# A change to a kernel

A Trainium2 kernel in raw Bass. Each change is traced through the code before it is run; then its result is given, and at the end why.

## The inputs

From the reference program:

~~~python
D_MODEL = 1024
BATCH = 1
SEQ = 128
DEPTH = 2
DEC_BATCH = 1
DEC_SEQ = 256
PAST_LEN = 128
GRID_W = 64
N_MIXERS = 2
N_RWKV_LAYERS = (DEPTH + 1) // 2
N_NA_LAYERS = DEPTH // 2
HEAD_DIM = 64
N_HEADS = D_MODEL // HEAD_DIM
DECAY_LORA = 64
ICLR_LORA = 64
GATE_LORA = 128
WIN_ROWS = 8
WIN_COLS = 16
N_GROUPS = 4
EXPERTS_PER_GROUP = 4
N_EXPERTS = N_GROUPS * EXPERTS_PER_GROUP
TOP_K_IN_GROUP = 2
D_EXPERT = 256
N_MOD = 6
NORM_EPS = 1e-6
GN_EPS = 64e-5
ATTN_BLOCK = 128
kernel_name = 'bidir_rwkv7_natten_hmoe_step'
~~~

The reference program's inputs, by name, type and shape:

~~~text
x_prompt: float32 [1, 128, 1024]
x_sample: float32 [1, 256, 1024]
c: float32 [1, 1024]
state_rwkv: float32 [1, 1, 2, 16, 64, 64]
cache_na_k: float32 [1, 1, 128, 16, 64]
cache_na_v: float32 [1, 1, 128, 16, 64]
c_ctx: float32 [1024]
norm_mix: float32 [2, 1024]
norm_ffn: float32 [2, 1024]
ada_w: float32 [2, 1024, 6144]
ada_b: float32 [2, 6144]
rwkv_mu: float32 [1, 6, 1024]
rwkv_w_r: float32 [1, 1024, 1024]
rwkv_w_k: float32 [1, 1024, 1024]
rwkv_w_v: float32 [1, 1024, 1024]
rwkv_w_o: float32 [1, 1024, 1024]
rwkv_w0: float32 [1, 2, 1024]
rwkv_w1: float32 [1, 2, 1024, 64]
rwkv_w2: float32 [1, 2, 64, 1024]
rwkv_a0: float32 [1, 2, 1024]
rwkv_a1: float32 [1, 2, 1024, 64]
rwkv_a2: float32 [1, 2, 64, 1024]
rwkv_g1: float32 [1, 1024, 128]
rwkv_g2: float32 [1, 128, 1024]
rwkv_k_k: float32 [1, 1024]
rwkv_k_a: float32 [1, 1024]
rwkv_r_k: float32 [1, 16, 64]
rwkv_lnx_g: float32 [1, 1024]
rwkv_lnx_b: float32 [1, 1024]
na_w_qkv: float32 [1, 1024, 3072]
na_w_o: float32 [1, 1024, 1024]
na_rpb: float32 [1, 16, 15, 31]
moe_w_grp: float32 [2, 1024, 4]
moe_b_grp: float32 [2, 4]
moe_w_exp: float32 [2, 1024, 16]
moe_b_exp: float32 [2, 16]
moe_w1: float32 [2, 16, 1024, 256]
moe_w3: float32 [2, 16, 1024, 256]
moe_w2: float32 [2, 16, 256, 1024]
final_norm: float32 [1024]
~~~

## The kernel

This version passes the check below. Parts that the changes do not touch are left out, as marked.

~~~python
from contextlib import ExitStack
import numpy as np
import concourse.bass as bass
from concourse import mybir
F32 = mybir.dt.float32
BF16 = mybir.dt.bfloat16
I32 = mybir.dt.int32
ALU = mybir.AluOpType
ACT = mybir.ActivationFunctionType
AX = mybir.AxisListType
P = 128
D = 1024
DC = D // P
CTX, LAT = 128, 256
T = CTX + LAT
NT = T // P
H, HD = 16, 64
NS = 6
PIECE = 2048
NE, DE = 16, 256
# ... lines 21 to 32 left out
GRID, ROWS = 64, LAT // 64
# ... lines 34 to 43 left out
    same = (s[:, None] // HD) == (s[None, :] // HD)
# ... lines 45 to 59 left out
    earlier = s[:, None] < s[None, :]
# ... lines 61 to 102 left out
        self.ident = sb("ident", [P, P])
# ... lines 104 to 112 left out
        self.s0t = sb("s0t", [P, 2, DC, HD])
# ... lines 114 to 126 left out
        self.psum = ctx.enter_context(nc.psum_tensor("psum", [P, 8, 512], F32))
# ... lines 128 to 136 left out
    def sem(self, name):
        self.phase_sems.append(self.nc.alloc_semaphore(name=name))
        return self.phase_sems[-1]
# ... lines 140 to 195 left out
    slot, before = n % NS, n - NS
# ... lines 197 to 199 left out
        sem, value = k.used[before]
# ... lines 201 to 218 left out
def phase_inputs(k):
    nc, a = k.nc, k.a
    consts_in, vec_in, x_in = k.sem("consts_in"), k.sem("vec_in"), k.sem("x_in")
    vec_t, vec_ok, x_t, x_half = k.sem("vec_t"), k.sem("vec_ok"), k.sem("x_t"), k.sem("x_half")
    sig_c = k.sem("sig_c")
    rows = [k.ws[0:n, 128 * i:128 * i + 128] for i, n in enumerate((128, 48, 96))]
# ... lines 225 to 231 left out
    def _(block):
        @block.sync
        def _(sp):
            sp.dma_start(k.ident[:], a["c_ident"]).then_inc(consts_in, 16)
# ... lines 236 to 242 left out
        def _(act):
# ... lines 244 to 254 left out
            nc.scalar.copy(x3[:, 4:8, :], k.psum[:, 4:8, 0:T]).then_inc(x_half, 1)
# ... lines 256 to 262 left out
        def _(pe):
# ... lines 264 to 271 left out
            pe.wait_ge(x_in, 32)
# ... lines 273 to 307 left out
        at = self.SQ
# ... lines 309 to 323 left out
    def mean_of_total(self, pe, sums=DC - 1):
# ... lines 325 to 353 left out
        at = self.mod_at + DC
# ... lines 355 to 375 left out
def phase_ada(k):
# ... lines 377 to 380 left out
    rows = k.ws[:, 0:512]
# ... lines 382 to 385 left out
    def _(block):
        @block.tensor
        def _(pe):
# ... lines 389 to 405 left out
            for t in range(4):
                last = nc.tensor.transpose(k.psum[:, 1, P * t:P * t + P], rows[:, P * t:P * t + P], k.ident[:])
# ... lines 408 to 412 left out
        def _(act):
# ... lines 414 to 418 left out
            nc.scalar.copy(rows, k.psum[:, 0, :]).then_inc(copied, 1)
# ... lines 420 to 439 left out
def phase_rwkv_project(k):
    nc = k.nc
    first = k.taken
# ... lines 443 to 449 stand in the diff
    FREE = [0, 0, 0, 8, 9, 11]
# ... lines 451 to 453 left out
    zeros, zero_ok, zero_out = k.slab[:, S_NKK, 0:512], k.sem("zero_ok"), k.sem("zero_out")
# ... lines 455 to 475 stand in the diff
        @block.tensor
# ... lines 477 to 525 left out
        def _(sp):
# ... lines 527 to 530 left out
            for i, name in enumerate(("rwkv_w2", "rwkv_a2")):
                sp.dma_start(k.slab[:, S_Y, D * i:D * i + D], k.a[name][0].rearrange("d r n -> (d r) n")).then_inc(lora_in, 16)
# ... lines 533 to 539 stand in the diff
            nc.gpsimd.tensor_copy(k.level[:].rearrange("p d l t -> p (d l t)"), masks[:, 4 * P:4 * P + 2 * len(LEVELS) * HD]).then_inc(masks_ok, 1)
            nc.gpsimd.tensor_copy(k.lower[:], masks[0:64, 4 * P + 2 * len(LEVELS) * HD:]).then_inc(masks_ok, 1)
        @block.scalar
        def _(act):
# ... lines 544 to 550 left out
            act.dma_start(masks[:, 4 * P:4 * P + 2 * len(LEVELS) * HD], k.a["c_level"]).then_inc(masks_in, 16)
            act.dma_start(masks[:, 4 * P + 2 * len(LEVELS) * HD:], k.a["c_lower"]).then_inc(masks_in, 16)
# ... lines 553 to 555 left out
            for d in range(2):
                act.dma_start(k.ws[0:HD, STATE[d]:STATE[d] + D].rearrange("i (h j) -> i h j", h=H),
# ... lines 558 to 567 left out
            for c in range(DC):
                act.wait_ge(proj, c + 1)
                nc.scalar.copy(r3[:, c, :], bank(c)[:, 0:T]).then_inc(read_out, 1)
# ... lines 571 to 575 left out
            nc.scalar.copy(t2, bank(DC + 1)[:, 0:T]).then_inc(read_out, 1)
# ... lines 577 to 580 left out
            for c in range(DC):
                act.wait_ge(proj, o + 1)
                nc.scalar.copy(k3[:, c, :], bank(o)[:, 0:T]).then_inc(read_out, 1)
                o += 1
            for j in range(4):
                for n in range(NT):
                    act.wait_ge(proj, o + 1)
                    nc.scalar.copy(v3[:, n, 256 * j:256 * j + 256], bank(o)[:, 0:256]).then_inc(read_out, 1)
# ... lines 589 to 592 left out
STATE = (2048, 6912)
ADA = [(0, j) for j in range(4, 12)] + [(1, j) for j in range(12)]
ADA_SLOTS = (5, 0, 1, 2)
def load_ada(k, eng, i):
    n, half = divmod(i, 2)
    layer, j = ADA[n]
    src = k.a["ada_w"][layer].rearrange("(c p) n -> p c n", p=P)[:, 4 * half:4 * half + 4, 512 * j:512 * j + 512]
    eng.dma_start(k.ring[:, ADA_SLOTS[i % 4], :].rearrange("p (c n) -> p c n", c=4), src).then_inc(k.ada_in[i % 4], 16)
def phase_scan(k):
# ... lines 602 to 604 left out
    def pair(name):
        return [k.sem(f"scan_{name}{d}") for d in range(2)]
    exp_ar, exp_kb, exp_rest, staged, rate_ok, first_ok, tmp_ok, rest_ok = (pair(n) for n in ("exp_ar", "exp_kb", "exp_rest", "staged", "rate_ok", "first_ok", "tmp_ok", "rest_ok"))
    a_done, a_ok, t_done, t_ok, x_done, x_ok, xt_done, xt_ok = (
        pair(n) for n in ("a_done", "a_ok", "t_done", "t_ok", "x_done", "x_ok", "xt_done", "xt_ok"))
    r_done, r_ok, u_done, u_ok, y_done, y_ok = (pair(n) for n in ("r_done", "r_ok", "u_done", "u_ok", "y_done", "y_ok"))
    half_done, half_ok, late_done, u_all = (pair(n) for n in ("half_done", "half_ok", "late_done", "u_all"))
    khat_ok, kt_done, kt_ok, s_done, s_copied, s_out, s_step, s_ok = (
        pair(n) for n in ("khat_ok", "kt_done", "kt_ok", "s_done", "s_copied", "s_out", "s_step", "s_ok"))
    band_done, band_ok, band_out, x_in = (pair(n) for n in ("band_done", "band_ok", "band_out", "x_in"))
    small_in, solved, z_ok, z_out = (k.sem("scan_" + n) for n in ("small_in", "solved", "z_ok", "z_out"))
    LV = len(LEVELS)
    TILE = [(0, 0), (1, 2), (2, 1)]
    SPREAD = [(c, e) for c in range(2) for e in range(2)]
    def at(step, q, per, local):
        return q * per + (4 * per * step + local)
    ROUNDS = [(step, q) for step in range(3) for q in range(4)]
    LAST = ROUNDS[-1]
    def place(r, d):
        return ROUNDS[r][1], TILE[ROUNDS[r][0]][d], r % 2
    ada_mul, ada_ok, sel_done, sel_ok, mod_ok = (k.sem("scan_" + n) for n in ("ada_mul", "ada_ok", "sel_done", "sel_ok", "mod_ok"))
    MOD_PAIRS = len(ADA) // 2
    z_done, z_read, scanned, mid_ok, centred = (pair(n) for n in ("z_done", "z_read", "scanned", "mid_ok", "centred"))
    kk_scaled, kk_ready, kk_squared, kk_summed, kk_floored, kk_rooted, kk_inverse, cast_done, nkk_ok, state_turned, state_ok, edges_ok, edge_zero = (
        k.sem("scan_" + n) for n in ("kk_scaled", "kk_ready", "kk_squared", "kk_summed", "kk_floored", "kk_rooted", "kk_inverse", "cast_done",
                                     "nkk_ok", "state_turned", "state_ok", "edges_ok", "edge_zero"))
    BATCH = [(0, 2), (2, DC)]
    CENTRES = [(0, 2), (2, 4), (4, DC)]
    Z = [(kind, c) for lo, hi in BATCH for kind in range(2) for c in range(lo, hi)]
    rate_in = [k.ws[:, RATES_T + T * i:RATES_T + T * i + T] for i in range(2)]
    lora = k.slab[:, S_Y, 0:2 * D]
# ... lines 636 to 638 left out
    state = [k.ws[0:HD, at:at + D] for at in STATE]
    k3, kk, sq = k.act3(S_K), k.act3(S_NKK), k.act3(S_AF)
    sums = k.psum[:, 1, T:T + 48]
    def z_bank(d, i):
        return k.psum[:, 4 * d + 3 * (i % 2), 0:T]
    def norms_of(v, b):
        return v[:, 6 * BATCH[b][0]:6 * BATCH[b][1]]
    class Dir:
        def __init__(self, d):
            w = k.ws[:, WORDS * d:WORDS * (d + 1)]
            lent = k.ring[:, 3 + d, :]
            self.ars, self.kbs = [], []
            for x in (w, lent):
                self.ars.append(x[:, 0:512].rearrange("p (c g t) -> p c g t", c=2, g=2))
                self.kbs.append(x[:, 512:1024].rearrange("p (g c t) -> p g c t", g=2, c=2))
# ... lines 654 to 666 left out
            self.band = lent[:, 1280:1536].rearrange("p (u n) -> p u n", u=4)
# ... lines 668 to 674 left out
            self.late = slice(64, 128) if d == 0 else slice(0, 64)
            self.early = slice(0, 64) if d == 0 else slice(64, 128)
            spots = k.a["bands"][d].rearrange("(u n) -> u n", u=4)
# ... lines 678 to 682 left out
    D2 = [Dir(0), Dir(1)]
# ... lines 684 to 687 left out
    band_blocks = (k.a["bands"].rearrange("d (b n) -> (d b) n", n=1040)[:, 0:1024]
                   .rearrange("b (i n) -> b i n", i=16)[:, :, 0:16])
    @k.block()
    def _(block):
        @block.tensor
# ... lines 693 to 698 stand in the diff
                    last.then_inc(xt_done[d], 1)
            def pairs(b, odd, g, done):
                for c in range(2):
                    for e in range(2):
                        rows = slice(64 * e, 64 * e + 64)
                        out = k.psum[:, b.bank + 2 * (1 - g) + e, 256 * c:256 * c + 256]
                        last = nc.tensor.matmul(out.rearrange("p (g t) -> p g t", g=2), b.kbs[odd][rows, g, c, :],
                                                b.ars[odd][rows, c, :, :], start=True, stop=True)
# ... lines 707 to 727 stand in the diff
                    for half in range(2):
                        i = 2 * n + half
                        pe.wait_ge(k.ada_in[i % 4], 16 * (i // 4 + 1))
                        w = k.ring[:, ADA_SLOTS[i % 4], :].rearrange("p (c n) -> p c n", c=4)
                        for c in range(4):
                            last = nc.tensor.matmul(k.psum[32 * c:32 * c + 32, 2, :], k.silu_c[:, 4 * half + c, to_rows], w[:, c, :],
                                                    start=i % 4 == 0, stop=i % 4 == 3)
                        last.then_inc(ada_mul, 1)
            def select(m):
                pe.wait_ge(ada_ok, m + 1)
# ... lines 738 to 741 left out
            def rates_in(lo, hi):
                for i in range(lo, hi):
# ... lines 744 to 747 left out
                    for d in range(2):
                        rows = slice(HD * d, HD * d + HD)
                        nc.tensor.matmul(z_bank(d, i), lora[rows, D * kind + c * P:D * kind + c * P + P], rate_in[kind][rows, :],
                                         start=True, stop=True).then_inc(z_done[d], 1)
            def sum_squares(lo, hi):
                for c in range(lo, hi):
# ... lines 754 to 758 left out
            def casts(lo, hi):
                for c in range(lo, hi):
                    if c >= 2:
                        pe.wait_ge(nkk_ok, c - 1)
                    for n in range(NT):
                        for e in range(2):
                            at = 6 * c + 2 * n + e
                            last = nc.tensor.matmul(k.psum[HD * e:HD * e + HD, (1, 5)[c % 2], P * n:P * n + P],
                                                    inverse[:, at:at + 1].to_broadcast([P, HD]), k.ident[:], start=True, stop=True)
# ... lines 768 to 770 left out
            rates_in(2, 6)
            pe.wait_ge(kk_floored, 1)
            sum_squares(2, 4)
            pe.wait_ge(kk_inverse, 1)
            casts(0, 2)
            bands(0)
            pe.wait_ge(nkk_ok, 1)
            sum_squares(4, 7)
# ... lines 779 to 785 stand in the diff
            rates_in(12, 14)
            casts(4, 6)
            rates_in(14, 16)
            casts(6, DC)
# ... lines 790 to 801 stand in the diff
                r = 4 * step + q
                for d, b in enumerate(D2):
                    pe.wait_ge(rest_ok[d], 2 * r + 2)
                    pe.wait_ge(y_ok[d], 2 * r + 2)
                    if 1 <= r <= 4:
# ... lines 807 to 819 stand in the diff
                        if i == 0:
                            pe.wait_ge(x_in[d], 32 * r + 32)
                            pe.wait_ge(a_ok[d], 4 * r + 2)
# ... lines 823 to 828 left out
                    for d, b in enumerate(D2):
                        pe.wait_ge(t_ok[d], LV * r + i + 1)
                        if i:
                            pe.wait_ge(xt_ok[d], LV * r + i)
                        for u in range(4):
# ... lines 834 to 842 stand in the diff
                        pe.wait_ge(khat_ok[d], 2 * r + 2)
                        for g in range(2):
                            for c in range(2):
                                last = nc.tensor.transpose(k.psum[:, b.bank + 3, P * (2 * g + c):P * (2 * g + c) + P],
                                                           b.kbs[odd][:, g, c, :], k.ident[:])
# ... lines 848 to 851 left out
                if step:
                    for d, b in enumerate(D2):
                        for c, e in SPREAD:
                            rows = slice(64 * e, 64 * e + 64)
                            nc.tensor.matmul(k.psum[:, b.bank + e, 64 * c:64 * c + 64], b.ars[odd][rows, c, 0, :], b.s0[rows, c, :],
# ... lines 857 to 868 left out
                def y_values(d):
# ... lines 870 to 872 left out
                    for c, e in SPREAD:
                        rows = slice(64 * e, 64 * e + 64)
                        nc.tensor.matmul(k.psum[rows, b.bank + 3 * e, P * c:P * c + P], b.v[:, c, e, :], b.ak[:, e, c, 1, :],
                                         start=c == 0, stop=False)
                def y_state(d):
                    b = D2[d]
                    for c, e in SPREAD:
                        rows = slice(64 * e, 64 * e + 64)
                        nc.tensor.matmul(k.psum[rows, b.bank + 3 * e, P * c:P * c + P], b.s0[rows, c, :], b.ars[odd][rows, c, 1, :],
# ... lines 882 to 904 left out
                for d, b in enumerate(D2):
                    pe.wait_ge(u_all[d], r + 1)
                    if step < 2:
                        for source in range(2):
                            for c, e in SPREAD:
                                out = k.psum[64 * e:64 * e + 64, b.bank + 1, 64 * c:64 * c + 64]
                                key = b.kt[:, source, c, 64 * e:64 * e + 64]
                                val = (b.v[:, c, e, :], b.u[:, 2 * e + c, :])[source]
                                w, x = (val, key) if step == 0 else (key, val)
                                last = nc.tensor.matmul(out, w, x, start=source == 0 and c == 0, stop=source == 1 and c == 1)
                        last.then_inc(s_done[d], 1)
                for d, b in enumerate(D2):
                    for c, e in SPREAD:
                        rows = slice(64 * e, 64 * e + 64)
                        out = k.psum[rows, b.bank + 3 * e, P * c:P * c + P]
                        last = nc.tensor.matmul(out, b.u[:, 2 * e + c, :], b.ab[:, e, c, 1, :], start=False, stop=c == 1)
                    last.then_inc(y_done[d], 1)
# ... lines 922 to 928 stand in the diff
            def exps(d, q, n, odd, which):
                b = D2[d]
                inc, exc = (b.p[:, bass.ds(2 * q, 2), bass.ds(n, 1), lo:lo + P].squeeze(2) for lo in (1, 0))
                ar, kb = b.ars[odd], b.kbs[odd]
                ins = (exc, inc, inc) if d == 0 else (inc, exc, exc)
                for i in which:
                    dst, sign = ((ar[:, :, 0, :], -1), (ar[:, :, 1, :], -1), (kb[:, 0, :, :], 1))[i]
# ... lines 936 to 944 stand in the diff
            def mod_copy(m):
                layer, j = ADA[2 * m]
                act.wait_ge(sel_done, m + 1)
                nc.scalar.copy(k.mod[:, 48 * layer + 4 * j:48 * layer + 4 * j + 8, :].rearrange("p (b t) s -> p b t s", b=2),
                               k.psum[:, 2, 0:16].rearrange("p (t b s) -> p b t s", t=4, b=2)).then_inc(sel_ok, 1)
            def sigmoids(lo, hi):
                for i in range(lo, hi):
# ... lines 952 to 965 left out
            for d in range(2):
                act.wait_ge(centred[d], 1)
                exps(d, *place(0, d), (0, 2))
            for d in range(2):
                exps(d, *place(0, d), (1,))
            sigmoids(4, 5)
            band_copy(0)
            sigmoids(5, 10)
# ... lines 974 to 986 stand in the diff
                r = 4 * step + q
                if (step, q) != LAST:
                    for d in range(2):
                        if r:
                            act.wait_ge(y_done[d], r)
                        exps(d, *place(r + 1, d), (1,))
# ... lines 993 to 996 left out
                for i, l in enumerate(LEVELS):
                    for d, b in enumerate(D2):
                        act.wait_ge(xt_done[d], LV * r + i + 1)
                        nc.scalar.copy(b.halves(b.xt, l)[:, :, :, 1 - d, :],
                                       b.halves(k.psum[:, b.bank + 2, :].rearrange("p (u t) -> p u t", u=4), l)[:, :, :, 1 - d, :]).then_inc(xt_ok[d], 1)
                if step < 2:
                    for d, b in enumerate(D2):
                        act.wait_ge(kt_done[d], r + 1)
                        nc.scalar.copy(b.kt.rearrange("p g c f -> p (g c f)"), k.psum[:, b.bank + 3, :]).then_inc(kt_ok[d], 1)
                for d, b in enumerate(D2):
                    act.wait_ge(r_done[d], r + 1)
                    nc.scalar.copy(b.r.rearrange("p (e c) n -> p e (c n)", e=2), k.psum[:, b.bank:b.bank + 2, 0:P]).then_inc(r_ok[d], 1)
                    if r + 2 < len(ROUNDS):
                        exps(d, *place(r + 2, d), (0,))
                for d, b in enumerate(D2):
                    act.wait_ge(u_done[d], r + 1)
                    nc.scalar.copy(b.u.rearrange("p u n -> p (u n)"), k.psum[:, b.bank + 2, 0:256]).then_inc(u_ok[d], 1)
                    if r + 2 < len(ROUNDS):
                        exps(d, *place(r + 2, d), (2,))
                if step == 0:
                    for d, b in enumerate(D2):
# ... lines 1018 to 1020 left out
                        nc.scalar.copy(b.s_ctx.rearrange("p c n -> p (c n)"), k.psum[:, b.bank + 1, 0:P]).then_inc(s_copied[d], 1)
                if r + 2 < len(ROUNDS):
                    band_copy(r + 2)
        @block.vector
        def _(dve):
            def scaled_ar(d, r):
                q, n, odd = place(r, d)
                ar = D2[d].ars[odd]
                nkk = k.act3(S_NKK)[:, bass.ds(2 * q, 2), bass.ds(P * n, P)]
                dve.wait_ge(exp_ar[d], r + 1)
                nc.vector.tensor_tensor(ar[:, :, 0, :], ar[:, :, 0, :], nkk, ALU.mult).then_inc(first_ok[d], 1)
            def scaled_kb(d, r):
                b = D2[d]
                kb = b.kbs[r % 2]
                dve.wait_ge(exp_kb[d], r + 1)
                dve.wait_ge(rate_ok[d], r + 1)
                nc.vector.scalar_tensor_tensor(kb[:, 1, :, :], b.rate, -1.0, kb[:, 0, :, :], ALU.mult, ALU.mult).then_inc(first_ok[d], 1)
            def scaled_rest(d, q, n, odd, r):
                b = D2[d]
                ar, kb = b.ars[odd], b.kbs[odd]
                toks = bass.ds(P * n, P)
                res, key = (k.act3(i)[:, bass.ds(2 * q, 2), toks] for i in (S_R, S_K))
                dve.wait_ge(exp_rest[d], r + 1)
                nc.vector.tensor_tensor(ar[:, :, 1, :], ar[:, :, 1, :], res, ALU.mult).then_inc(rest_ok[d], 1)
                for c in range(2):
                    nc.vector.tensor_scalar(b.tmp[:, c, :], b.a[:, bass.ds(2 * q + c, 1), toks].squeeze(1),
# ... lines 1047 to 1051 left out
                dve.wait_ge(first_ok[d], 2 * r + 2)
                nc.vector.tensor_tensor(kb[:, 0, :, :], kb[:, 0, :, :], b.tmp, ALU.mult).then_inc(rest_ok[d], 1)
            def masked(r, d, i):
                b = D2[d]
                dve.wait_ge(a_done[d], 2 * r + i + 1)
                src = k.psum[:, b.bank + 2 * i:b.bank + 2 * i + 2, :].rearrange("p e (c g t) -> p (e c) g t", c=2, g=2)
                dst = (b.ab, b.ak)[i].rearrange("p e c g t -> p (e c) g t")
                for part, cols in ((slice(0, P), b.late), (b.early, b.early)):
                    mask = k.causal[part, d, :, cols].unsqueeze(1).to_broadcast([part.stop - part.start, 4, 2, 64])
                    nc.vector.tensor_tensor(dst[part, :, :, cols], src[part, :, :, cols], mask, ALU.mult).then_inc(a_ok[d], 1)
            def scans(lo, hi):
                for c in range(lo, hi):
                    for d in range(2):
# ... lines 1065 to 1077 stand in the diff
            def floor(b):
                dve.wait_ge(kk_summed, BATCH[b][1])
                nc.vector.tensor_scalar(norms_of(norm2, b), norms_of(sums, b), 1e-24, None, ALU.max).then_inc(kk_floored, 1)
# ... lines 1081 to 1088 stand in the diff
            for b in D2:
                nc.vector.memset(b.p[:, :, :, 0:1], 0.0).then_inc(edge_zero, 1)
            for c in range(*BATCH[0]):
                nc.vector.tensor_scalar(kk[:, c, :], k3[:, c, :], k.vec[:, V_KK + c:V_KK + c + 1], None, ALU.mult).then_inc(kk_scaled, 1)
            dve.wait_ge(edge_zero, 2)
            scans(0, 1)
            floor(0)
# ... lines 1096 to 1102 stand in the diff
                scaled_kb(d, 0)
            for d in range(2):
                scaled_rest(d, *place(0, d), 0)
            scans(2, 4)
            centre(1)
            floor(1)
# ... lines 1109 to 1124 stand in the diff
                nc.vector.memset(b.ab[b.late, :, :, :, b.early], 0.0).then_inc(y_ok[d], 1)
            for step, q in ROUNDS:
# ... lines 1127 to 1135 stand in the diff
                        src = k.psum[:, b.bank, 0:256].rearrange("p (u b m) -> p u b m", u=4, m=1 << l)
# ... lines 1137 to 1142 stand in the diff
                        src = k.psum[:, b.bank + 1, 0:256].rearrange("p (u b m) -> p u b m", u=4, m=1 << l)
                        nc.vector.tensor_tensor(early, early, src, ALU.add).then_inc(x_ok[d], 1)
                    if more:
                        scaled_rest(i, *place(r + 1, i), r + 1)
                ahead = r + 2 < len(ROUNDS)
# ... lines 1148 to 1160 left out
                if step == 1:
                    for d, b in enumerate(D2):
# ... lines 1163 to 1172 left out
                        nc.vector.tensor_tensor(k.s0t[:, d, bass.ds(2 * q, 2), :], b.s, w_mid, ALU.mult).then_inc(s_ok[d], 1)
                for d, b in enumerate(D2):
# ... lines 1175 to 1178 left out
                    for e in range(2):
                        rows = slice(64 * e, 64 * e + 64)
# ... lines 1181 to 1191 left out
        def _(pool):
            def rates(d, r):
                b, (q, n, _) = D2[d], place(r, d)
                toks = bass.ds(P * n, P)
                nc.gpsimd.tensor_tensor(b.rate, k.act3(S_NKK)[:, bass.ds(2 * q, 2), toks], b.a[:, bass.ds(2 * q, 2), toks],
# ... lines 1197 to 1220 left out
            def squares(lo, hi):
                for c in range(lo, hi):
                    if c < BATCH[0][1]:
# ... lines 1224 to 1236 left out
            for d in range(2):
                pool.wait_ge(z_read[d], len(Z))
                pool.wait_ge(first_ok[d], 2)
                pool.wait_ge(band_out[d], 32)
                rates(d, 1)
            pool.wait_ge(state_ok, 2)
            for step, q in ROUNDS:
                odd = q % 2
                r = 4 * step + q
                for d, b in enumerate(D2):
# ... lines 1247 to 1252 left out
                    nc.gpsimd.tensor_copy(b.s0, k.s0t[:, d, bass.ds(2 * q, 2), :]).then_inc(staged[d], 1)
                if step < 2:
                    for d, b in enumerate(D2):
# ... lines 1256 to 1258 left out
                        for g in range(2):
                            nc.gpsimd.tensor_tensor(b.kbs[odd][:, g, :, :], b.kbs[odd][:, g, :, :], w_end, ALU.mult).then_inc(khat_ok[d], 1)
                if r + 2 < len(ROUNDS):
                    for d in range(2):
                        pool.wait_ge(first_ok[d], 2 * r + 4)
                        pool.wait_ge(band_out[d], 32 * r + 64)
# ... lines 1265 to 1267 left out
        @block.sync
        def _(sp):
# ... lines 1270 to 1276 stand in the diff
                    sp.wait_ge(band_out[d], 32 * r + 32)
                sp.dma_start(small, band_blocks).then_inc(small_in, 16)
            def store_inverse(r):
                sp.wait_ge(z_ok, 2 * r + 2)
                if r:
                    for d in range(2):
                        sp.wait_ge(x_in[d], 32 * r)
                for i, z in enumerate((solution, solution_t)):
                    sp.dma_start(z_blocks[i], z).then_inc(z_out, 16)
            def load_inverse(r):
                sp.wait_ge(z_out, 32 * r + 32)
                for d, b in enumerate(D2):
                    if r:
                        sp.wait_ge(late_done[d], r)
                    sp.dma_start(b.xt, b.z_rows[1]).then_inc(x_in[d], 16)
                for d, b in enumerate(D2):
                    if r and r <= 8:
                        sp.wait_ge(s_done[d], r)
                    sp.dma_start(b.x, b.z_rows[0]).then_inc(x_in[d], 16)
# ... lines 1296 to 1300 left out
            for step, q in ROUNDS:
# ... lines 1302 to 1320 left out
def residual(k, dve, x, c, acc, gate_at, sem):
    for s, (t0, t1) in enumerate(((0, CTX), (CTX, T))):
        k.nc.vector.scalar_tensor_tensor(x[:, c, t0:t1], acc[:, t0:t1], k.mod[:, gate_at + c, s:s + 1], x[:, c, t0:t1],
                                         ALU.mult, ALU.add).then_inc(sem, 1)
def phase_rwkv_out(k):
# ... lines 1326 to 1331 left out
    (block_in, cast_in, x_in, rates_sum, bonus_a, bonus_b, bonus_t, mean_done, less_mean, y_squared, var_done, var_eps, var_root,
# ... lines 1333 to 1342 left out
    def _(block):
        @block.tensor
        def _(pe):
# ... lines 1346 to 1365 left out
            pe.wait_ge(x_in, 32)
# ... lines 1367 to 1423 left out
        def _(act):
            for c in range(DC):
# ... lines 1426 to 1429 left out
                nc.scalar.copy(af[:, c, :], k.psum[:, 3 + c % 2, 0:T]).then_inc(bonus_read, 1)
            act.wait_ge(var_eps, 1)
            nc.scalar.activation(root, var, ACT.Sqrt).then_inc(var_root, 1)
            for c in range(DC):
                act.wait_ge(x_turned, c + 1)
                nc.scalar.copy(x[:, c, :], k.psum[:, 3 + c % 2, 0:T]).then_inc(x_read, 1)
# ... lines 1436 to 1446 left out
        def _(dve):
            nc.vector.tensor_scalar(omka2, k.omka[:], 2.0, None, ALU.mult).then_inc(omka2_ok, 1)
            dve.wait_ge(omka2_ok, 1)
            for c in range(DC):
                dve.wait_ge(mean_done, c + 1)
                nc.vector.scalar_tensor_tensor(y[:, c, :], k.psum[:, c % 2, 0:T], -1.0 / HD, y[:, c, :], ALU.mult, ALU.add).then_inc(less_mean, 1)
# ... lines 1453 to 1465 left out
            nc.vector.tensor_scalar(var, k.psum[0:H, 2, 0:T], 1.0 / HD, GN_EPS, ALU.mult, ALU.add).then_inc(var_eps, 1)
# ... lines 1467 to 1490 left out
def load_router(k, layer, eng, sem):
# ... lines 1492 to 1494 left out
    for n, lo, hi in (("grp", 0, 4), ("exp", 4, 20)):
        eng.dma_start(w[:, :, lo:hi], a["moe_w_" + n][layer].rearrange("(c p) n -> p c n", p=P)).then_inc(sem, 16)
        eng.dma_start(bias[:, lo:hi], a["moe_b_" + n][layer].partition_broadcast(P)).then_inc(sem, 16)
    eng.dma_start(k.ws[:, 180:192], a["c_order"]).then_inc(sem, 16)
    eng.dma_start(k.ws[:, 1024:1024 + P + 2 * NT + THRESHOLDS + 2 * PAIRS], a["c_count"]).then_inc(sem, 16)
def phase_router(k, layer, h_slab):
# ... lines 1501 to 1505 left out
    h, rows = k.act3(h_slab), k.tok3(S_R)
# ... lines 1507 to 1514 left out
    at = [192]
# ... lines 1516 to 1527 left out
    at[0] = 1200
# ... lines 1529 to 1537 left out
    both, ones = k.ones16[:, P:P + NT * NE], k.ones16[:, 0:P]
# ... lines 1539 to 1545 left out
    def _(block):
# ... lines 1547 to 1590 left out
        def _(act):
# ... lines 1592 to 1596 left out
            nc.scalar.activation(gexp, rel, ACT.Exp).then_inc(exps, 1)
            act.wait_ge(top_ok, 1)
            nc.scalar.activation(e2, m2_of, ACT.Exp).then_inc(exps, 1)
# ... lines 1600 to 1606 left out
        def _(dve):
# ... lines 1608 to 1677 left out
            dve.wait_ge(exps, 2)
# ... lines 1679 to 1685 left out
def phase_moe(k, layer, x_slab, name, v_gain, mod_at):
# ... lines 1687 to 1710 left out
    rows = [k.slab[:, S_R, D * i:D * i + D] for i in range(2)]
# ... lines 1712 to 1738 left out
    def _(block):
# ... lines 1740 to 1863 left out
        def _(act):
# ... lines 1865 to 1873 left out
            for s in range(PAIRS):
# ... lines 1875 to 1884 left out
                nc.scalar.copy(ys[s % 2][0:n, 0:512], k.psum[0:n, 5, :]).then_inc(y_half0, 1)
# ... lines 1886 to 1944 left out
def phase_qkv(k):
# ... lines 1946 to 1965 left out
    def _(block):
# ... lines 1967 to 2003 left out
        def _(act):
# ... lines 2005 to 2010 left out
            for half in range(2):
                for e in range(6):
                    row = e + 5 - half
                    src = bass.AP(tensor=a["scratch"].tensor, offset=row * P, ap=[[1, GRID], [15 * P, H], [1, GRID]])
                    act.dma_start(bias[64 * half:64 * half + 64, :, e, :], src).then_inc(bias_in, 16)
            for o in range(28):
                act.wait_ge(proj, o + 1)
                if o < 8:
                    nc.scalar.mul(q3[:, o, CTX:T].rearrange("p (r n) -> p r n", n=GRID),
                                  bank(o)[:, CTX:T].rearrange("p (r n) -> p r n", n=GRID)[:, :, ::-1], HD ** -0.5).then_inc(q_lat, 1)
                    nc.scalar.mul(q3[:, o, 0:CTX], bank(o)[:, 0:CTX], HD ** -0.5).then_inc(read_out, 1)
                elif o < 16:
                    nc.scalar.copy(k3[:, o - 8, :], bank(o)[:, 0:T]).then_inc(read_out, 1)
                else:
                    j, n = divmod(o - 16, NT)
                    nc.scalar.copy(v3[:, n, 256 * j:256 * j + 256], bank(o)[:, 0:256]).then_inc(read_out, 1)
        @block.vector
        def _(dve):
# ... lines 2029 to 2033 left out
            for g in range(4):
                part = bias[:, 4 * g:4 * g + 4].rearrange("p h e n -> p (h e) n")
                nc.vector.tensor_tensor(part, part, cap.unsqueeze(1).to_broadcast([P, 24, GRID]), ALU.min).then_inc(capped, 1)
            dve.wait_ge(kc_done, 1)
            nc.vector.tensor_copy(kc.rearrange("p c t -> p (c t)").rearrange("p (b n) -> p b n", b=2), k.psum[:, 6:8, :]).then_inc(kc_ok, 1)
def phase_attention(k):
# ... lines 2040 to 2052 left out
        at = 1792 * (c % 3) + LK * (2 * e + t)
        return k.ws[:, at:at + LK]
    def probs_ctx(c, e):
        at = 1792 * (c % 3) + 4 * LK + CTX * e
# ... lines 2057 to 2059 left out
        at = PT + 1792 * (c % 2) + (1024 * e + 256 * j)
        return k.ws[:, at:at + 256]
    def turned_ctx(c, e):
        at = PT + 1792 * (c % 2) + 768 + 128 * e
# ... lines 2064 to 2070 left out
    def _(block):
        @block.tensor
        def _(pe):
            def scores(c, t):
                if c:
                    pe.wait_ge(e_ok, EXPS * (c - 1) + (6, EXPS)[t])
                toks = slice(CTX + P * t, CTX + P * t + P)
# ... lines 2078 to 2145 left out
        def _(act):
            def exps(c, u):
                if u == 0 and c >= 3:
                    act.wait_ge(t_done, 4 * (c - 2))
                e, t = UNITS[u]
                top = stats(c, 6 + u, 1)
                act.wait_ge(lat_max, 4 * c + u + 1)
                nc.scalar.activation(probs(c, e, t)[:, 0:LAT], probs(c, e, t)[:, 0:LAT], ACT.Exp, bias=top, scale=-1.0,
                                     accum_out=stats(c, 16 + u, 1)).then_inc(e_ok, 1)
                nc.scalar.activation(probs(c, e, t)[:, LAT:LK], score_bank(e, t)[:, LAT:LK], ACT.Exp, bias=top,
                                     accum_out=stats(c, 20 + u, 1)).then_inc(e_ok, 1)
                if t == 0:
                    nc.scalar.activation(probs_ctx(c, e), score_bank(e, 0)[:, LK:LK + CTX], ACT.Exp,
                                         bias=stats(c, SELF_TOP[e], 1), accum_out=stats(c, 24 + e, 1)).then_inc(e_ok, 1)
            def turn_out(c, e):
# ... lines 2161 to 2163 left out
                if e == 0:
                    at = PT + 1792 * (c % 2) + 512
                    nc.scalar.copy(k.ws[:, at:at + 512], k.psum[:, 5, :]).then_inc(pt_act, 1)
                else:
                    nc.scalar.copy(turned(c, 1, 2), k.psum[:, 5, 0:256]).then_inc(pt_act, 1)
# ... lines 2169 to 2175 left out
        def _(dve):
# ... lines 2177 to 2185 left out
            def lat_maxima(c, u):
                e, t = UNITS[u]
                lo = GRID * (2 - 2 * t)
# ... lines 2189 to 2330 left out
def kernel(**inputs):
# ... lines 2332 to 2344 left out
    a["bands"] = nc.dram_tensor("bands", (2, 4 * 8320), F32, kind="Internal").ap()
# ... lines 2346 to 2350 left out
~~~

## The check

Each version is built for the chip and then run in the instruction-level simulator with its race detector on. The run must end, and the outputs must be finite and agree with the reference within bounds. A version can fail by a data race, a semaphore race, a deadlock, NaN or inf, wrong values, a read of memory that it has not written, or a refusal by the build. The simulator fills memory that was never written with NaN and refuses most reads of bytes that still belong to an earlier tile. The race detector takes semaphore waits and drains, with what follows from them, as order. Queue order serves between TensorE's matmuls and transposes, except in the row-tile case below; on another engine it does not order a compute instruction's write after an earlier compute instruction's read, whatever the distance. It also counts as data races, when nothing orders them, two engines on one PSUM bank and 32-partition quadrant, reads included; two matmuls from different row tiles of one tiling mode into one bank and quadrant; and two Pool instructions in which different Q7 cores both read or both write the same 16 partitions, the cores being counted from each operand's start partition. A wait on an engine's compute instruction covers its earlier compute instructions. Most reads of SBUF or PSUM bytes last written under another tensor's name are refused, padding included.

## Change 1, to the kernel above

~~~diff
--- before.py
+++ after.py
@@ -443,7 +443,7 @@
     k.taken += 14
     mixed, prepared = k.sem("mixed"), k.sem("mix_prepared")
     proj, read_out = k.sem("proj"), k.sem("proj_read")
-    step, step_late = k.sem("shift_step"), k.sem("shift_step_late")
+    step = k.sem("shift_step")
     h, both = k.act3(S_PF), k.act3(S_PB)
     MU = [0, 1, 4, 5, 2, 3]
     mix = [k.act3(i) for i in (S_AF, S_AB, S_Y, S_AF, S_AB, S_AF)]
@@ -455,21 +455,22 @@
     masks, masks_in, tables_in, masks_ok = k.ws[:, 8000:8000 + 4 * P + 2 * len(LEVELS) * HD + 256], k.sem("late_masks_in"), k.sem("tables_in"), k.sem("masks_ok")
     def bank(o):
         return k.psum[:, o % 8, :]
-    def add_sides(ops, lo, hi, sem):
+    def add_sides(lo, hi):
         for t0, t1_ in ((0, CTX), (CTX, T)):
-            ops.tensor_tensor(both[:, lo:hi, t0 + 1:t1_ - 1], h[:, lo:hi, t0:t1_ - 2], h[:, lo:hi, t0 + 2:t1_], ALU.add).then_inc(sem, 1)
-            ops.tensor_copy(both[:, lo:hi, t0:t0 + 1], h[:, lo:hi, t0 + 1:t0 + 2]).then_inc(sem, 1)
-            ops.tensor_copy(both[:, lo:hi, t1_ - 1:t1_], h[:, lo:hi, t1_ - 2:t1_ - 1]).then_inc(sem, 1)
+            nc.vector.tensor_tensor(both[:, lo:hi, t0 + 1:t1_ - 1], h[:, lo:hi, t0:t1_ - 2], h[:, lo:hi, t0 + 2:t1_], ALU.add).then_inc(step, 1)
+            nc.vector.tensor_copy(both[:, lo:hi, t0:t0 + 1], h[:, lo:hi, t0 + 1:t0 + 2]).then_inc(step, 1)
+            nc.vector.tensor_copy(both[:, lo:hi, t1_ - 1:t1_], h[:, lo:hi, t1_ - 2:t1_ - 1]).then_inc(step, 1)
     @k.block()
     def _(block):
         @block.vector
         def _(dve):
-            add_sides(nc.vector, 0, 4, step)
+            add_sides(0, 4)
             dve.wait_ge(step, 6)
             for i, mu in enumerate(MU):
                 for c in range(DC):
                     if i == 0 and c == 4:
-                        dve.wait_ge(step_late, 6)
+                        add_sides(4, DC)
+                        dve.wait_ge(step, 12)
                     dve.wait_ge(prepared, DC * i + c + 1)
                     nc.vector.scalar_tensor_tensor(mix[i][:, c, :], both[:, c, :], k.vec[:, V_MU + 8 * mu + c:V_MU + 8 * mu + c + 1],
                                                    mix[i][:, c, :], ALU.mult, ALU.add).then_inc(mixed, 1)
@@ -533,7 +534,6 @@
             sp.wait_ge(lora_in, 32)
         @block.gpsimd
         def _(pool):
-            add_sides(nc.gpsimd, 4, DC, step_late)
             nc.gpsimd.memset(zeros, 0.0).then_inc(zero_ok, 1)
             pool.wait_ge(masks_in, 48)
             nc.gpsimd.tensor_copy(k.causal[:].rearrange("p d k t -> p (d k t)"), masks[:, 0:4 * P]).then_inc(masks_ok, 1)
@@ -693,6 +693,8 @@
         def _(pe):
             def turn_x(r, i):
                 for d, b in enumerate(D2):
+                    if i == 0:
+                        pe.wait_ge(a_ok[d], 4 * r + 4)
                     pe.wait_ge(x_ok[d], LV * r + i + 1)
                     for u in range(4):
                         last = nc.tensor.transpose(k.psum[:, b.bank + 2, P * u:P * u + P], b.x[:, u, :], k.ident[:])
@@ -707,21 +709,15 @@
                 last.then_inc(done, 1)
             def bands(r):
                 odd = r % 2
-                for d in range(2):
+                for d, b in enumerate(D2):
                     pe.wait_ge(first_ok[d], 2 * r + 2)
-                for half in range(2):
-                    if half:
-                        for d in range(2):
-                            pe.wait_ge(band_done[d], 2 * r + 1)
                     for c in range(2):
-                        for d, b in enumerate(D2):
-                            e = (half + d) % 2
-                            rows = slice(64 * e, 64 * e + 64)
-                            sides = (b.ars[odd][rows, c, 0, :], b.kbs[odd][rows, 1, c, :])
-                            last = nc.tensor.matmul(k.psum[:, b.bank + 2, P * (2 * e + c):P * (2 * e + c) + P], sides[d], sides[1 - d],
-                                                    start=True, stop=True)
-                            if c == 1:
-                                last.then_inc(band_done[d], 1)
+                        for e, h in ((0, 0), (1, 1), (0, 1), (1, 0)):
+                            rows, toks = slice(64 * e, 64 * e + 64), slice(64 * h, 64 * h + 64)
+                            sides = (b.ars[odd][rows, c, 0, toks], b.kbs[odd][rows, 1, c, toks])
+                            at = 256 * d + 64 * (2 * e + c)
+                            last = nc.tensor.matmul(k.psum[toks, 6, at:at + 64], sides[d], sides[1 - d], start=True, stop=True)
+                    last.then_inc(band_done[d], 1)
             def modulate(m):
                 for n in (2 * m, 2 * m + 1):
                     to_rows = slice(2, 34) if n % 2 == 0 else slice(0, 32)
@@ -779,7 +775,6 @@
             rates_in(6, 8)
             sum_squares(7, DC)
             rates_in(8, 12)
-            pe.wait_ge(band_ok[0], 2)
             modulate(0)
             pe.wait_ge(kk_inverse, 2)
             casts(2, 4)
@@ -790,12 +785,11 @@
             for d in range(2):
                 pe.wait_ge(z_read[d], len(Z))
                 for c in range(DC):
-                    last = nc.tensor.transpose(k.psum[:, 4 * d, HD * c:HD * c + HD], state[d][:, c * P:c * P + P], k.ident[0:HD, 0:HD])
+                    last = nc.tensor.transpose(k.psum[:, 4 * d + 3, HD * c:HD * c + HD], state[d][:, c * P:c * P + P], k.ident[0:HD, 0:HD])
             last.then_inc(state_turned, 1)
-            pe.wait_ge(ada_ok, 1)
-            pe.wait_ge(band_ok[1], 2)
+            for d in range(2):
+                pe.wait_ge(band_ok[d], 1)
             bands(1)
-            pe.wait_ge(state_ok, 2)
             pe.wait_ge(nkk_ok, DC)
             for step, q in ROUNDS:
                 odd = q % 2
@@ -807,13 +801,15 @@
                         pe.wait_ge(s_copied[d], r)
                     pairs(b, odd, 1, a_done[d])
                     if d == 0 and r < MOD_PAIRS:
-                        if r == 0:
-                            pe.wait_ge(band_ok[0], 4)
                         select(r)
                 for d, b in enumerate(D2):
                     if d == 0 and r < MOD_PAIRS:
                         pe.wait_ge(sel_ok, r + 1)
-                    pe.wait_ge(band_ok[d], 2 * min(r + 2, len(ROUNDS)))
+                    if r == 0:
+                        pe.wait_ge(state_ok, d + 1)
+                    if d == 1:
+                        for n in range(2):
+                            pe.wait_ge(band_ok[n], min(r + 2, len(ROUNDS)))
                     pairs(b, odd, 0, a_done[d])
                 for i, l in enumerate(LEVELS):
                     for d, b in enumerate(D2):
@@ -834,9 +830,6 @@
                             last = nc.tensor.matmul(k.psum[:, b.bank + 1, 64 * u:64 * u + 64], b.xt[:, u, :], b.t1[:, u, :],
                                                     start=True, stop=True)
                         last.then_inc(x_done[d], 1)
-                    if i == 0:
-                        for d in range(2):
-                            pe.wait_ge(a_ok[d], 4 * r + 4)
                     turn_x(r, i)
                 if step < 2:
                     for d, b in enumerate(D2):
@@ -922,7 +915,6 @@
                 if r + 2 < len(ROUNDS):
                     bands(r + 2)
                 if r + 1 < MOD_PAIRS:
-                    pe.wait_ge(band_ok[0], 2 * min(r + 3, len(ROUNDS)))
                     modulate(r + 1)
         @block.scalar
         def _(act):
@@ -936,9 +928,8 @@
                     nc.scalar.activation(dst, ins[i], ACT.Exp, scale=DECAY * (sign if d == 0 else -sign)).then_inc((exp_ar, exp_rest, exp_kb)[i][d], 1)
             def band_copy(r):
                 for d, b in enumerate(D2):
-                    act.wait_ge(band_done[d], 2 * r + 2)
-                    for h in (slice(0, 64), slice(64, 128)):
-                        nc.scalar.copy(b.band[h], k.psum[h, b.bank + 2, :].rearrange("p (u t) -> p u t", u=4)[:, :, h]).then_inc(band_ok[d], 1)
+                    act.wait_ge(band_done[d], r + 1)
+                    nc.scalar.copy(b.band.rearrange("p u n -> p (u n)"), k.psum[:, 6, 256 * d:256 * d + 256]).then_inc(band_ok[d], 1)
             def rows_copy(m):
                 act.wait_ge(ada_mul, 4 * m + 4)
                 nc.scalar.copy(D2[0].rows, k.psum[:, 2, :]).then_inc(ada_ok, 1)
@@ -974,13 +965,13 @@
             roots(1)
             sigmoids(10, 16)
             rows_copy(0)
-            for d in range(2):
-                act.wait_ge(centred[d], 2)
-                exps(d, *place(1, d), (0, 2))
             for d, b in enumerate(D2):
                 act.wait_ge(centred[d], 3)
                 nc.scalar.activation(k.ep0[:, d, :, :], b.p[:, :, :, 0], ACT.Exp, scale=DECAY).then_inc(edges_ok, 1)
                 nc.scalar.activation(k.epe[:, d, :, :], b.p[:, :, :, P], ACT.Exp, scale=-DECAY).then_inc(edges_ok, 1)
+            for d in range(2):
+                act.wait_ge(centred[d], 2)
+                exps(d, *place(1, d), (0, 2))
             band_copy(1)
             for step, q in ROUNDS:
                 odd = q % 2
@@ -1065,13 +1056,13 @@
                         p = k.slab[:, (S_PF, S_PB)[d], :].rearrange("p (c t) -> p c t", c=DC)
                         dve.wait_ge(z_read[d], Z.index((0, c)) + 1)
                         nc.vector.tensor_tensor_scan(p[:, c, :], reset, p[:, c, :], 0.0, ALU.mult, ALU.add).then_inc(scanned[d], 1)
-            def centre(b):
+            def centre(b, ways=(0, 1)):
                 lo, hi = (NT * c for c in CENTRES[b])
-                for d in range(2):
+                for d in ways:
                     p = k.slab[:, (S_PF, S_PB)[d], :].rearrange("p (n t) -> p n t", t=P + 1)[:, lo:hi, :]
                     dve.wait_ge(scanned[d], CENTRES[b][1])
                     nc.vector.tensor_copy(mid[d][:, lo:hi], p[:, :, P // 2]).then_inc(mid_ok[d], 1)
-                for d in range(2):
+                for d in ways:
                     p = k.slab[:, (S_PF, S_PB)[d], :].rearrange("p (n t) -> p n t", t=P + 1)[:, lo:hi, :]
                     dve.wait_ge(mid_ok[d], b + 1)
                     nc.vector.tensor_tensor(p, p, mid[d][:, lo:hi].unsqueeze(2).to_broadcast([P, hi - lo, P + 1]), ALU.subtract).then_inc(centred[d], 1)
@@ -1081,8 +1072,8 @@
             def invert(b):
                 dve.wait_ge(kk_rooted, b + 1)
                 nc.vector.reciprocal(norms_of(inverse, b), norms_of(norm, b)).then_inc(kk_inverse, 1)
-            def divide(b):
-                for c in range(*BATCH[b]):
+            def divide(lo, hi):
+                for c in range(lo, hi):
                     dve.wait_ge(cast_done, c + 1)
                     nc.vector.scalar_tensor_tensor(kk[:, c, :], kk[:, c, :], -1.0, k.psum[:, (1, 5)[c % 2], 0:T],
                                                    ALU.mult, ALU.mult).then_inc(nkk_ok, 1)
@@ -1096,7 +1087,7 @@
             scans(1, 2)
             centre(0)
             invert(0)
-            divide(0)
+            divide(0, 2)
             dve.wait_ge(nkk_ok, 2)
             for d in range(2):
                 scaled_ar(d, 0)
@@ -1109,16 +1100,19 @@
             scans(4, 6)
             invert(1)
             scans(6, DC)
-            divide(1)
+            divide(2, 4)
+            centre(2, (0,))
+            divide(4, 6)
+            centre(2, (1,))
+            divide(6, DC)
             dve.wait_ge(nkk_ok, DC)
             for d in range(2):
                 scaled_ar(d, 1)
                 scaled_kb(d, 1)
-            centre(2)
             dve.wait_ge(state_turned, 1)
             dve.wait_ge(edges_ok, 4)
             for d, (e, n) in enumerate(((k.ep0, 1), (k.epe, 2))):
-                nc.vector.tensor_tensor(k.s0t[:, d, :, :], k.psum[:, 4 * d, :].rearrange("p (c i) -> p c i", c=DC),
+                nc.vector.tensor_tensor(k.s0t[:, d, :, :], k.psum[:, 4 * d + 3, :].rearrange("p (c i) -> p c i", c=DC),
                                         e[:, d, :, n:n + 1].to_broadcast([P, DC, HD]), ALU.mult).then_inc(state_ok, 1)
             for d, b in enumerate(D2):
                 nc.vector.memset(b.ak[b.late, :, :, :, b.early], 0.0).then_inc(y_ok[d], 1)
@@ -1127,9 +1121,9 @@
                 odd = q % 2
                 r = 4 * step + q
                 more = (step, q) != LAST
-                for i in range(2):
-                    for d in range(2):
-                        masked(r, d, i)
+                masked(r, 0, 0)
+                masked(r, 1, 0)
+                masked(r, 0, 1)
                 for i, l in enumerate(LEVELS):
                     for d, b in enumerate(D2):
                         dve.wait_ge(t_done[d], LV * r + i + 1)
@@ -1137,6 +1131,8 @@
                         mask = k.level[:, d, i, :].rearrange("p (b m) -> p b m", m=1 << l)
                         nc.vector.tensor_tensor(b.t1.rearrange("p u (b m) -> p u b m", m=1 << l), src,
                                                 mask.unsqueeze(1).to_broadcast([P, 4, 64 >> l, 1 << l]), ALU.mult).then_inc(t_ok[d], 1)
+                    if i == 0:
+                        masked(r, 1, 1)
                     for d, b in enumerate(D2):
                         early = b.halves(b.x, l)[:, :, :, d, :]
                         dve.wait_ge(x_done[d], LV * r + i + 1)
@@ -1270,7 +1266,7 @@
             new = k.a["new_state"][0, 0]
             def fetch_small(r):
                 for d, b in enumerate(D2):
-                    sp.wait_ge(band_ok[d], 2 * r + 2)
+                    sp.wait_ge(band_ok[d], r + 1)
                     for h in range(2):
                         sp.dma_start(b.band_rows[h], b.band[64 * h:64 * h + 64]).then_inc(band_out[d], 16)
                 for d in range(2):
~~~

### Trace

1. The diff in order, without judgement.
   - Projection phase: `add_sides` moves wholly to `nc.vector`; `step_late` goes, and `step` reaches 6 and then 12. Buffers `both` and `h`.
   - `turn_x`: gains `a_ok[d] >= 4*r + 4` at `i == 0`. Banks 2 and 6, if `b.bank` is 4d as `z_bank` and the state code suggest.
   - `bands`: writes `k.psum[toks, 6, at:at + 64]` for both directions. The `band_done` wait between halves goes, leaving one increment per direction.
   - PE program: `band_ok` waits go ahead of `modulate` and `select`; state transposes move to bank `4*d + 3`; the `ada_ok` wait before `bands(1)` goes; `state_ok` moves to round 0's second `pairs`; `band_ok` counts halve.
   - ACT: `band_copy` becomes one copy per direction from bank 6; the edge exponentials move before `exps(place(1))`.
   - DVE: `centre` takes `ways`; `divide` takes a range; `centre(2)` is split; `s0t` reads bank 4d+3; `masked(r, 1, 1)` moves into level 0.
   - SP: `fetch_small` waits for `r + 1`.

2. Shift sums. Are columns 4..7 of `both` ready when mixed? `add_sides(0, 4)` gives 6 increments: two spans of three instructions. At `i == 0, c == 4`, `add_sides(4, DC)` gives six more, and `dve.wait_ge(step, 12)` precedes the read. All twelve are on one engine. The operands are SBUF adds and copies, legal on VectorE. The removed Pool work leaves `zeros` as Pool's first write, which did not depend on it. This place closes on `step` 12.

3. `turn_x`, round 0. Could it overwrite bank 6 before `masked(0, 1, 1)` reads it? That masking reads banks 6 and 7 and raises `a_ok[1]` to 4; `turn_x(0, 0)` for d=1 waits for 4. Could that form a cycle? DVE reaches `masked(0, 1, 1)` after the two `t_ok` increments of level 0, needing `t_done` (PE work guarded by `a_ok >= 2`) and `a_done[1] >= 2` from `pairs`, both earlier on PE. For r=5 the values are 24 and 22; for r=11, 48 and 46. The order closes without a cycle.

4. `bands`, row tiles. Original: half 0 sends d=0 from e=0 into bank 2 and d=1 from e=1 into bank 6; before half 1 come `pe.wait_ge(band_done[d], 2 * r + 1)` for both. So matmuls from the other 64 rows entered a bank only after a semaphore.
   New, r=0, d=0, c=0: `for e, h in ((0, 0), (1, 1), (0, 1), (1, 0))`.
   - (0,0): operand rows 0..63, output partitions 0..63, bank 6, columns 0..63.
   - (1,1): rows 64..127, output 64..127, columns 128..191.
   - (0,1): rows 0..63, output 64..127, columns 0..63.
   - (1,0): rows 64..127, output 0..63, columns 128..191.
   All four contract 64 rows into 64 output partitions, so they share a tiling mode. The second and third enter bank 6, quadrants 2 and 3, from different row tiles; the first and fourth do so in quadrants 0 and 1. Does anything order them? The only increment is `last.then_inc(band_done[d], 1)` after both values of c; no wait stands inside the four. Disjoint columns do not help, since the rule goes by bank and quadrant. The Trainium skill's PSUM page says that different row tiles may not access one bank at the same time and that software must synchronise them, and reports collisions even at small widths. The check withholds queue order across row tiles. This is unordered on every call, in the first one `bands(0)` already.

5. Does the passing code's other use of split rows show a guard that could carry over? `pairs` places e in `b.bank + 2 * (1 - g) + e`, a separate bank; the state matmuls use `b.bank + e`; `y_state` uses `b.bank + 3 * e`; `rates_in` uses `z_bank(d, i)`, separate by d. None puts two row tiles together. Nothing there orders the new matmuls.

6. `band_copy` against `bands`. ACT does `act.wait_ge(band_done[d], r + 1)` for d=0 and reads `k.psum[:, 6, 0:256]`, all four quadrants. PE raises `band_done[0]` after d=0's eight matmuls, and then writes d=1's eight matmuls into bank 6, columns 256..511, with only `first_ok[1]` awaited. Does any wait keep ACT off until d=1 ends? The d=1 wait stands in the second loop trip, after d=0's copy. Does PE wait for d=0's copy before d=1? In `bands`, no. So a ScalarE read and TensorE writes meet in one bank and the same quadrants, a second unordered pair. The PSUM page states that such a pair collides even at disjoint columns. It repeats for r=1 and r=11.

7. Removed PE waits. `modulate(0)` and `select` use bank 2, which `bands` no longer writes, so the dropped `band_ok[0]` is not missed there. In round 0, `pairs(b, odd, 0)` for d=1 writes banks 6 and 7 after `band_ok[0]` and `band_ok[1]` reach 2, one increment per copy: copies 0 and 1. At round 5 it needs 7; at round 11 the cap is 12, and twelve copies exist. Those counts agree. `bands(1)` waits for `band_ok >= 1` on both, covering reuse of bank 6.

8. State transposes. Banks 3 and 7 are last read as z banks, covered by `z_read[d] >= len(Z)`. DVE reads them under `state_turned`; `pairs(…, 0)` for d=0 writes banks 2 and 3 only after `state_ok >= 1`, and for d=1 after 2. DVE produces them in that order. Closed.

9. DVE and ACT reordering. The edges need `centred[d] >= 3`, produced by `centre(2, (0,))` and `centre(2, (1,))`, both ahead of DVE's `scaled_ar(d, 1)`, which needs ACT's later `exps`. `divide(4, 6)` and `divide(6, DC)` depend on PE casts, which do not wait for those exponentials. No cycle appears in the printed lines. `fetch_small` at `r + 1` matches one increment per copy.

10. Weighing. Step 4's pair has no wait on any schedule and occurs in the first `bands` call; step 6's pair follows in the same call. No deadlock was found ahead of them. The forecast is a data race in PSUM bank 6, first between matmuls of different row tiles, with the ACT read against d=1's matmuls behind it.

Verdict before the run: it fails with a data race (chance of passing: 4 in 100).

### Result

The version failed with a data race.

~~~text
PsumBankConflict: PSUM bank conflict (core 0): PE WRITE(psum) and the earlier PE WRITE(psum) both use PSUM bank 6, partitions 64-95, and nothing orders them: the earlier instruction is PE instruction #355 and engine PE is only synchronized with PE instructions through #353. PSUM collision: two Tensor Engine matmuls from different row tiles (stationary operands at SBUF partitions 64 and 0, tiling mode 64x64) write the same PSUM bank quadrant (partitions 64-127 and 64-127) without ordering. The PE array runs different row tiles of one tiling mode concurrently; on trn2 this is NRT error 1004 (PSUM_COLLISION) at 4 or more fp32 columns per matmul and silently wrong sums at 1-2 columns.
Prior Instruction I-1018 :  PE Matmult out=[dt.float32@psum_set+265344:[[4096, 64], [1, 64]]] in=[dt.float32@ws_set+623424:[[9728, 64], [1, 64]], dt.float32@ws_set+622656:[[9728, 64], [1, 64]]] start_tensor_calc=True stop_tensor_calc=True tile_size=(64, 64) tile_position=(64, 64) 
Current Instruction I-1019 :  PE Matmult out=[dt.float32@psum_set+265216:[[4096, 64], [1, 64]]] in=[dt.float32@ws_set+832:[[9728, 64], [1, 64]], dt.float32@ws_set+64:[[9728, 64], [1, 64]]] start_tensor_calc=True stop_tensor_calc=True tile_size=(64, 64) tile_position=(0, 64) 
~~~

## Trying a fix

Step 4 found this: I-1018, tile (64, 64), is its `(1, 1)` and I-1019, tile (0, 64), its `(0, 1)`, both on partitions 64-127 of bank 6 with no wait. The `band_done` wait between halves must return; step 6's ScalarE read needs curing too.

~~~diff
--- before.py
+++ after.py
@@ -710,13 +710,18 @@
             def bands(r):
                 odd = r % 2
-                for d, b in enumerate(D2):
+                for d in range(2):
                     pe.wait_ge(first_ok[d], 2 * r + 2)
-                    for c in range(2):
-                        for e, h in ((0, 0), (1, 1), (0, 1), (1, 0)):
-                            rows, toks = slice(64 * e, 64 * e + 64), slice(64 * h, 64 * h + 64)
-                            sides = (b.ars[odd][rows, c, 0, toks], b.kbs[odd][rows, 1, c, toks])
-                            at = 256 * d + 64 * (2 * e + c)
-                            last = nc.tensor.matmul(k.psum[toks, 6, at:at + 64], sides[d], sides[1 - d], start=True, stop=True)
-                    last.then_inc(band_done[d], 1)
+                for half in range(2):
+                    if half:
+                        pe.wait_ge(band_done[0], r + 1)
+                    for d, b in enumerate(D2):
+                        for c in range(2):
+                            for e in range(2):
+                                h = (e + half) % 2
+                                rows, toks = slice(64 * e, 64 * e + 64), slice(64 * h, 64 * h + 64)
+                                sides = (b.ars[odd][rows, c, 0, toks], b.kbs[odd][rows, 1, c, toks])
+                                at = 256 * d + 64 * (2 * e + c)
+                                last = nc.tensor.matmul(k.psum[toks, 6, at:at + 64], sides[d], sides[1 - d], start=True, stop=True)
+                    last.then_inc(band_done[half], 1)
             def modulate(m):
                 for n in (2 * m, 2 * m + 1):
@@ -929,5 +934,5 @@
             def band_copy(r):
                 for d, b in enumerate(D2):
-                    act.wait_ge(band_done[d], r + 1)
+                    act.wait_ge(band_done[1], r + 1)
                     nc.scalar.copy(b.band.rearrange("p u n -> p (u n)"), k.psum[:, 6, 256 * d:256 * d + 256]).then_inc(band_ok[d], 1)
             def rows_copy(m):
~~~

Within a half each row tile keeps its own pair of quadrants in both directions; `band_done[0]` orders the halves, and `band_done[1]` holds both copies until all sixteen matmuls end. Each semaphore still rises once a round, and `band_ok` guards the next use of bank 6. Waiting for both directions' `first_ok` first repeats the passing kernel. The new risk is a hidden fault in the moved DVE and ACT work, whose neighbours are partly left out. Chance of passing: 85 in 100.

The patched version passed the check.

The run confirms that the regrouping into halves, `pe.wait_ge(band_done[0], r + 1)` and the ACT wait on `band_done[1]` together leave no race for the checker; the patched version was not run on a chip. It cures the fault. Given up is the overlap of d=0's copy with d=1's matmuls. A separate bank per row tile, as in `pairs`, would also keep the row tiles apart, so the wait between halves is not the only cure for them. It would cost the single packed bank, and by itself it would not order ACT's copy of d=0 against d=1's matmuls. Neither wait was tested alone.

## Why change 1 failed

The deciding rule is that different row tiles of one tiling mode must not write one bank and quadrant unordered. It stands in the check and on the Trainium skill's PSUM page. Before the change, `pe.wait_ge(band_done[d], 2 * r + 1)` between the halves protected these lines. At 64 fp32 columns per matmul a chip would meet error 1004, so the fault is real there too.

The trace in hindsight. The forecast was right, and step 4 decided it by listing the four matmuls with their row tiles and quadrants. Step 6's second pair, the ScalarE copy of d=0 against d=1's matmuls in bank 6, was not reached by the failing run, so no run shows it by itself; the patched version does not have it, since both copies now follow both directions' matmuls. Steps 3 and 8 took `b.bank` as 4d, which rests on left-out lines; bank 6 is written literally in `bands`. The passing run keeps the shift sums, the split `centre` and the `masked` order of the change, which settles those doubts for the checker.

To carry over. When matmuls from different row tiles of one tiling mode write one PSUM bank, list each one's row tile and output quadrants, and look for a semaphore wait or a drain that orders any two that share a quadrant from different row tiles.
